# Input-normalisation prologue: transposed-x evacuation, gain multiply and low-part split redistributed over ScalarE, VectorE and GpSimd, with keys/values matmuls issued earlier

A Trainium2 kernel in raw Bass, reviewed for correctness before it was run.

## The reference

~~~python
import jax, jax.numpy as jnp
from jax import lax
import numpy as np
D_MODEL = 1024
BATCH = 1
SEQ = 1024
DEPTH = 1
DEC_BATCH = 8
DEC_SEQ = 1
PAST_LEN = 2048
PAGE_SIZE = 128
N_HEADS = 16
HEAD_DIM = 64
N_KV_HEADS = 4
GROUP = N_HEADS // N_KV_HEADS
ATTN_WIDTH = N_HEADS * HEAD_DIM
KV_WIDTH = N_KV_HEADS * HEAD_DIM
WINDOW = 128
ATTN_BLOCK = WINDOW
ATTN_SCALE = HEAD_DIM ** -0.5
NEG_BIG = -1e30
SGU_CHUNK = 128
SGU_WIDTH = D_MODEL
SGU_GROUPS = 8
SGU_GROUP_DIM = SGU_WIDTH // SGU_GROUPS
D_FF = 4 * D_MODEL
EPS = 1e-6
IN_SIZES = (SGU_WIDTH, SGU_WIDTH, ATTN_WIDTH, KV_WIDTH, KV_WIDTH, D_MODEL, D_MODEL)
IN_WIDTH = sum(IN_SIZES)
IN_OFFSETS = tuple(int(o) for o in np.cumsum(IN_SIZES)[:-1])
kernel_name = "hybrid_gated_sgu_swa_decoder_step"
def rmsnorm(x, g):
    xf = x.astype(jnp.float32)
    y = xf * lax.rsqrt(jnp.mean(xf * xf, axis=-1, keepdims=True) + EPS)
    return (y * g.astype(jnp.float32)).astype(x.dtype)
def alibi_slopes():
    h = jnp.arange(1, N_HEADS + 1, dtype=jnp.float32)
    return jnp.exp2(-8.0 * h / N_HEADS)
def in_proj(x, ln1_g, w_in):
    xn = rmsnorm(x, ln1_g)
    h = xn @ w_in
    u, v, q, k, va, ga, gb = jnp.split(h, IN_OFFSETS, axis=-1)
    u = jax.nn.gelu(u)
    v = jax.nn.gelu(v)
    lead = x.shape[:-1]
    q = q.reshape(lead + (N_KV_HEADS, GROUP, HEAD_DIM))
    k = k.reshape(lead + (N_KV_HEADS, HEAD_DIM))
    va = va.reshape(lead + (N_KV_HEADS, HEAD_DIM))
    return u, v, q, k, va, ga, gb
def sink_attend(q, k, v, dist, valid, sinks, slopes):
    s = jnp.einsum('...qhgd,...shd->...hgqs', q, k).astype(jnp.float32) * ATTN_SCALE
    s = s - slopes.reshape(N_KV_HEADS, GROUP, 1, 1) * dist.astype(jnp.float32)
    s = jnp.where(valid, s, NEG_BIG)
    sink = jnp.broadcast_to(sinks.astype(jnp.float32).reshape(N_KV_HEADS, GROUP, 1, 1), s.shape[:-1] + (1,))
    p = jax.nn.softmax(jnp.concatenate([s, sink], axis=-1), axis=-1)[..., :-1]
    return jnp.einsum('...hgqs,...shd->...qhgd', p.astype(v.dtype), v)
def swa_prompt(q, k, v, sinks, slopes):
    B, T = q.shape[0], q.shape[1]
    nb = T // ATTN_BLOCK
    qb = q.reshape(B, nb, ATTN_BLOCK, N_KV_HEADS, GROUP, HEAD_DIM)
    kb = k.reshape(B, nb, ATTN_BLOCK, N_KV_HEADS, HEAD_DIM)
    vb = v.reshape(B, nb, ATTN_BLOCK, N_KV_HEADS, HEAD_DIM)
    prev = lambda a: jnp.concatenate([jnp.zeros_like(a[:, :1]), a[:, :-1]], axis=1)
    kband = jnp.concatenate([prev(kb), kb], axis=2)
    vband = jnp.concatenate([prev(vb), vb], axis=2)
    qi = jnp.arange(ATTN_BLOCK)[:, None] + ATTN_BLOCK
    kj = jnp.arange(2 * ATTN_BLOCK)[None, :]
    diff = qi - kj
    blk = jnp.arange(nb)[:, None, None]
    key_ok = (blk * ATTN_BLOCK + kj[None] - ATTN_BLOCK) >= 0
    valid = (((diff >= 0) & (diff <= WINDOW))[None] & key_ok)[:, None, None]
    o = sink_attend(qb, kband, vband, diff, valid, sinks, slopes)
    w = min(WINDOW, T)
    return o.reshape(B, T, ATTN_WIDTH), k[:, T - w:], v[:, T - w:]
def swa_sample(q, k, v, cache_k, cache_v, sinks, slopes):
    T = q.shape[1]
    w_buf = cache_k.shape[1]
    kf = jnp.concatenate([cache_k, k], axis=1)
    vf = jnp.concatenate([cache_v, v], axis=1)
    diff = (jnp.arange(T)[:, None] + w_buf) - jnp.arange(w_buf + T)[None, :]
    valid = (diff >= 0) & (diff <= WINDOW)
    o = sink_attend(q, kf, vf, diff, valid, sinks, slopes)
    return o.reshape(q.shape[0], T, ATTN_WIDTH), kf[:, T:], vf[:, T:]
def causal_mix_matrix(sgu_w):
    mask = jnp.tril(jnp.ones((SGU_CHUNK, SGU_CHUNK), dtype=bool))
    return sgu_w * mask.astype(sgu_w.dtype)
def sgu_prompt(u, v, g, sgu_w, sgu_b):
    B, T, _ = v.shape
    nc = T // SGU_CHUNK
    vn = rmsnorm(v, g).reshape(B, nc, SGU_CHUNK, SGU_GROUPS, SGU_GROUP_DIM)
    mixed = jnp.einsum('gts,bcsgd->bctgd', causal_mix_matrix(sgu_w), vn) + sgu_b.T[None, None, :, :, None]
    return u * mixed.reshape(B, T, SGU_WIDTH)
def sgu_sample(u, v, g, sgu_w, sgu_b):
    Bd, T, _ = v.shape
    vn = rmsnorm(v, g)
    vg = vn.reshape(Bd, T, SGU_GROUPS, SGU_GROUP_DIM)
    w = causal_mix_matrix(sgu_w)[:, :T, :T]
    mixed = jnp.einsum('gts,bsgd->btgd', w, vg) + sgu_b[:, :T].T[None, :, :, None]
    return u * mixed.reshape(Bd, T, SGU_WIDTH), vn
def merge_and_ffn(x, a, b, ga, gb, w_oa, w_ob, w_out, ln2_g, w_up, w_down):
    h = jax.nn.sigmoid(ga) * (a @ w_oa) + jax.nn.sigmoid(gb) * (b @ w_ob)
    x = x + h @ w_out
    xn = rmsnorm(x, ln2_g)
    return x + jnp.square(jax.nn.relu(xn @ w_up)) @ w_down
def setup_inputs(seed: int = 0) -> dict:
    key = jax.random.key(seed)
    ks = jax.random.split(key, 20)
    nrm = lambda k, shape, scale: jax.random.normal(k, shape, jnp.float32) * scale
    gain = lambda k, shape: 1.0 + nrm(k, shape, 0.02)
    cache_shape = (DEPTH, DEC_BATCH, WINDOW, N_KV_HEADS, HEAD_DIM)
    return {
        "x_prompt": nrm(ks[0], (BATCH, SEQ, D_MODEL), 1.0),
        "x_sample": nrm(ks[1], (DEC_BATCH, DEC_SEQ, D_MODEL), 1.0),
        "cache_k_win": nrm(ks[2], cache_shape, 1.0),
        "cache_v_win": nrm(ks[3], cache_shape, 1.0),
        "ln1_g": gain(ks[4], (DEPTH, D_MODEL)),
        "w_in": nrm(ks[5], (DEPTH, D_MODEL, IN_WIDTH), D_MODEL ** -0.5),
        "sgu_norm_g": gain(ks[6], (DEPTH, SGU_WIDTH)),
        "sgu_w": nrm(ks[7], (DEPTH, SGU_GROUPS, SGU_CHUNK, SGU_CHUNK), 0.5 * SGU_CHUNK ** -0.5),
        "sgu_b": 1.0 + nrm(ks[8], (DEPTH, SGU_GROUPS, SGU_CHUNK), 0.1),
        "attn_sinks": nrm(ks[9], (DEPTH, N_HEADS), 1.0),
        "w_oa": nrm(ks[10], (DEPTH, SGU_WIDTH, D_MODEL), SGU_WIDTH ** -0.5),
        "w_ob": nrm(ks[11], (DEPTH, ATTN_WIDTH, D_MODEL), ATTN_WIDTH ** -0.5),
        "w_out": nrm(ks[12], (DEPTH, D_MODEL, D_MODEL), D_MODEL ** -0.5),
        "ln2_g": gain(ks[13], (DEPTH, D_MODEL)),
        "w_up": nrm(ks[14], (DEPTH, D_MODEL, D_FF), D_MODEL ** -0.5),
        "w_down": nrm(ks[15], (DEPTH, D_FF, D_MODEL), D_FF ** -0.5),
        "lnf_g": gain(ks[16], (D_MODEL,)),
    }
def reference(x_prompt, x_sample, cache_k_win, cache_v_win, ln1_g, w_in, sgu_norm_g, sgu_w, sgu_b,
              attn_sinks, w_oa, w_ob, w_out, ln2_g, w_up, w_down, lnf_g):
    slopes = alibi_slopes().astype(jnp.float32)
    xp, xs = x_prompt, x_sample
    kp_l, vp_l, ks_l, vs_l, sv_l = [], [], [], [], []
    for l in range(DEPTH):
        u, v, q, k, va, ga, gb = in_proj(xp, ln1_g[l], w_in[l])
        a = sgu_prompt(u, v, sgu_norm_g[l], sgu_w[l], sgu_b[l])
        b, kw, vw = swa_prompt(q, k, va, attn_sinks[l], slopes)
        xp = merge_and_ffn(xp, a, b, ga, gb, w_oa[l], w_ob[l], w_out[l], ln2_g[l], w_up[l], w_down[l])
        kp_l.append(kw)
        vp_l.append(vw)
        u, v, q, k, va, ga, gb = in_proj(xs, ln1_g[l], w_in[l])
        a, vrows = sgu_sample(u, v, sgu_norm_g[l], sgu_w[l], sgu_b[l])
        b, kw, vw = swa_sample(q, k, va, cache_k_win[l], cache_v_win[l], attn_sinks[l], slopes)
        xs = merge_and_ffn(xs, a, b, ga, gb, w_oa[l], w_ob[l], w_out[l], ln2_g[l], w_up[l], w_down[l])
        ks_l.append(kw)
        vs_l.append(vw)
        sv_l.append(vrows)
    y_prompt = rmsnorm(xp, lnf_g)
    y_sample = rmsnorm(xs, lnf_g)
    new_k_win_prompt = jnp.stack(kp_l)
    new_v_win_prompt = jnp.stack(vp_l)
    new_k_win_sample = jnp.stack(ks_l)
    new_v_win_sample = jnp.stack(vs_l)
    new_sgu_v_sample = jnp.stack(sv_l)
    return (y_prompt, y_sample, new_k_win_prompt, new_v_win_prompt, new_k_win_sample, new_v_win_sample, new_sgu_v_sample)
_drawn_inputs = setup_inputs
def setup_inputs(seed=0):
    import zlib
    import numpy as np
    out = dict(_drawn_inputs(seed))
    spreads = {}
    factors = {'ln1_g': 2.717, 'sgu_norm_g': 19.523, 'ln2_g': 3.099, 'lnf_g': 23.461, 'attn_sinks': 5.943}
    for name, (base, spread) in spreads.items():
        noise = np.random.default_rng([zlib.crc32(name.encode()), seed]).standard_normal(out[name].shape)
        drawn = base * np.exp(spread * noise) if base else spread * noise
        out[name] = __import__('jax').numpy.asarray(drawn.astype(out[name].dtype))
    for name, factor in factors.items():
        out[name] = (out[name] * factor).astype(out[name].dtype)
    return out
~~~

## The kernel before

This version passed the check below.

Parts that the change does not touch are left out, as marked.

~~~python
from contextlib import ExitStack
import concourse.bass as bass
from concourse import mybir
from concourse.alu_op_type import AluOpType as ALU
F32 = mybir.dt.float32
F32R = mybir.dt.float32r
ACT = mybir.ActivationFunctionType
ds = bass.ds
class Chain:
    def __init__(self, eng, sem):
        self.eng, self.sem, self.n, self.local, self.outer = eng, sem, 0, 0, []
    def link(self, instruction):
        instruction.then_inc(self.sem, 1)
        self.local += 1
        self.eng.wait_ge(self.sem, self.n + self.local)
    def enter(self, i, per):
        self.outer.append((self.n + self.local, per))
        self.n, self.local = self.n + self.local + i * per, 0
    def leave(self, turns):
        before, per = self.outer.pop()
        assert self.local == per, self.local
        self.n, self.local = before + turns * per, 0
def build_trunk(nc, x_prompt, x_sample, cache_k, cache_v, ln1_g, w_in, sgu_norm_g, sgu_w, sgu_b,
                sinks, w_oa, w_ob, w_out, ln2_g, w_up, w_down, lnf_g,
                y_prompt, y_sample, k_win_p, v_win_p, k_win_s, v_win_s, sgu_v_s, x_keep, xn_keep, h_keep, rs_keep):
    P = 128
    SEQ, D = x_prompt.shape[1], x_prompt.shape[2]
    NB = x_sample.shape[0]
    T = SEQ + NB
    NT = 3
    TN = T // NT
    KT = D // P
    NBLK = SEQ // P
    NTOK = NBLK + 1
    W, NG, HD = cache_k.shape[2], cache_k.shape[3], cache_k.shape[4]
    H = sinks.shape[1]
    HPG = H // NG
    GS = sgu_w.shape[1]
    NC = w_up.shape[2] // D
    EPS = 1e-6
    SCALE = float(HD) ** -0.5
    ROWS = [P] * NBLK + [NB]
    assert T == NT * TN and TN <= 512 and W == P and HD == 64 and HPG == 4 and GS == KT and NB * H == P
    OU, OV, OQ = 0, D, 2 * D
    OK = OQ + H * HD
    OVA = OK + NG * HD
    OGA = OVA + NG * HD
    OGB = OGA + D
    w_in, w_oa, w_ob, w_out = w_in[0], w_oa[0], w_ob[0], w_out[0]
    w_up, w_down = w_up[0], w_down[0]
    JA = 0
    JB = JA + 3 * NG
    JW = JB + KT
    NS = (JB + 3) * NT
    NU = NG * NBLK
    assert NBLK == 8 and KT == 8 and NT == 3 and NG % 2 == 0
    with ExitStack() as ctx:
# ... lines 58 to 70 left out
        ACTB = KT * T * 4
# ... lines 72 to 95 left out
        YS = 4
# ... lines 97 to 101 left out
        CB = NB * NG * HD * 4
# ... lines 103 to 117 left out
        HT = T // 2
        HN = HT // 2
        MH = KT // 2
        MW = MH * P
# ... lines 122 to 148 left out
        SW = 2 * P + 1
# ... lines 150 to 155 left out
        sgu_raw = place("sgu_raw", [P, GS, P], F32, r_s + 4 * T)
        rstd_b = place("rstd_b", [P, T], F32, r_s)
        xp_hi = [place(f"xp_hi{n}", [P, MH, HT], F32R, at_) for n, at_ in enumerate((r_3, r_s + 4 * T))]
        xp_lo = [place(f"xp_lo{n}", [P, MH, HT], F32R, at_ + 4 * MH * HT) for n, at_ in enumerate((r_3, r_s + 4 * T))]
        tmp = place("tmp", [P, D], F32, o)
        p_t = [p_t0, sb("p_t1", [P, 2, HPG, P])]
        g1_row = sb("g1_row", [P, P])
        BP = NB // 4 * (NG // 2)
        QW = 2 * HPG
        assert BP * QW == 4 * QW == 32
        q_pad = place("q_pad", [P, 4, BP * (32 + QW)], F32, r_s + 4 * T + 4 * GS * P)
        dp_pad = place("dp_pad", [P, 4, BP * (32 + QW)], F32, r_s + 4 * T + 4 * GS * P + 16 * BP * (32 + QW))
        assert r_s + 4 * T + 4 * GS * P + 32 * BP * (32 + QW) <= o
        ck_t = [place(f"ck_t{n}", [P, 2, NG, P], F32, at_) for n, at_ in enumerate((r_3 + 2 * CB, o))]
        XS, XB = 5, 4 * KT * P
        assert 4 * D + 3 * XB <= 4 * HPG * T and 2 * XB <= 8 * HPG * SW
        xg = [place(f"xg{n}", [P, KT, P], F32, at_) for n, at_ in enumerate(
            [r_2 + 4 * D + XB * n for n in range(3)] + [r_s + 1024 + 8 * HPG * P + XB * n for n in range(2)])]
        ps = ctx.enter_context(nc.psum_tensor("ps", [P, 8, 512], F32))
        def pset(s, rows=slice(0, P)):
            return ps[rows, 3 * s:3 * s + 3, 0:TN]
        KA = KT // 2
        def kv_part(n):
            return ps[:, (7, 1, 5)[n], 0:3 * P if n < 2 else 2 * P + NB]
        def bank_of(n):
            return ps[:, n % NT if n != NT + 1 else 4, 0:TN]
        def turned(t):
            first = 2 + 2 * (t % 2)
            return ps[:, first:first + 2, :].rearrange("p a (k q) -> p (a k) q", q=P)
        def by3(ap):
            return ap.rearrange("p (b t) -> p b t", b=NT)
        def toks(t):
            return slice(t * P, t * P + ROWS[t])
        def sem(name):
            return ctx.enter_context(nc.semaphore(name))
        w_loaded = [sem("w_loaded0"), sem("w_loaded1")]
        w_hi_ready, w_split = sem("w_hi_ready"), sem("w_split")
        job_done = sem("job_done")
        bank_done, bank_hi, bank_free, gate_free = sem("bank_done"), sem("bank_hi"), sem("bank_free"), sem("gate_free")
        small_in, g1_in, g1_turned, g1_ready = sem("small_in"), sem("g1_in"), sem("g1_turned"), sem("g1_ready")
        const_ready = sem("const_ready")
        chain_a, chain_v, chain_p = sem("chain_a"), sem("chain_v"), sem("chain_p")
        x_in = [sem(f"x_in{t}") for t in range(NTOK)]
        sq_done, rstd_done, rstd_spread = sem("sq_done"), sem("rstd_done"), sem("rstd_spread")
        xt_done, xt_moved, xt_moved_v, x_kept = (sem(n) for n in ("xt_done", "xt_moved", "xt_moved_v", "x_kept"))
        xg_done, xn_ready, xhi_done, xn_done = sem("xg_done"), sem("xn_ready"), sem("xhi_done"), sem("xn_done")
        abias_ready = sem("abias_ready")
        kv_turned, v_moved, tail_ready, tail_out = sem("kv_turned"), sem("v_moved"), sem("tail_ready"), sem("tail_out")
        scores_ready, scores_masked = sem("scores_ready"), sem("scores_masked")
        exp_done, rden_done, probs_ready, probs_turned = sem("exp_done"), sem("rden_done"), sem("probs_ready"), sem("probs_turned")
        pt_a, pt_v = sem("pt_a"), sem("pt_v")
        pv_done = sem("pv_done")
        o_moved = sem("o_moved")
        ck_in, cv_in, dk_turned, dk_moved, dst_ready = sem("ck_in"), sem("cv_in"), sem("dk_turned"), sem("dk_moved"), sem("dst_ready")
        dcv_done, dcv_moved = sem("dcv_done"), sem("dcv_moved")
        dprod_ready, ds_ready, dmasked, dexp = sem("dprod_ready"), sem("ds_ready"), sem("dmasked"), sem("dexp")
        dprobs, dp_turned, dp_moved, dpv_done, do_ready, db_ready = (sem(n) for n in ("dprobs", "dp_turned", "dp_moved", "dpv_done", "do_ready", "db_ready"))
        dbias_ready, pads_zero, q_pad_ready = sem("dbias_ready"), sem("pads_zero"), sem("q_pad_ready")
        nsink_ready = sem("nsink_ready")
        sgu_in, sgu_masked, wt_turned, wt_ready = sem("sgu_in"), sem("sgu_masked"), sem("wt_turned"), sem("wt_ready")
        gain_in = sem("gain_in")
        gate_ready, vt_turned, v_rstd, vn_ready, mixed, mix_ready = (sem(n) for n in ("gate_ready", "vt_turned", "v_rstd", "vn_ready", "mixed", "mix_ready"))
        vs_stored = sem("vs_stored")
        vsq_ready, vsq_added, vss_ready, vvar_ready, vs_ready, vsq_all = (sem(n) for n in ("vsq_ready", "vsq_added", "vss_ready", "vvar_ready", "vs_ready", "vsq_all"))
        xn_kept = [sem(f"xn_kept{n}") for n in range(XS)]
        kv_in, kv_done = sem("kv_in"), sem("kv_done")
        xn_in = {(kh, th): sem(f"xn_in{kh}{th}") for kh in range(2) for th in range(2)}
# ... lines 223 to 241 left out
        NM = 6 + 2 * NC
        HALVES = 14 * NM
        G_OB, G_V, G_U, G_GA, G_OA, G_OUT, G_UP = range(7)
# ... lines 245 to 304 left out
        OUT_AT = ((0, 0), (0, 0), (0, 1), (1, 1), (1, 0), (1, 1), (0, 1))
        C_ORDER = ((0, 0), (1, 0), (1, 1), (0, 1))
        C_LAST = (1, 4, 5, 6)
# ... lines 308 to 315 left out
        FIN = {4: (0,), 5: (1,), 10: (2,), 11: (3,), 12: (4,), 13: (5, 6)}
        FIN_UP = {6: (0,), 7: (1,), 10: (2,), 11: (3,), 12: (4,), 13: (5, 6)}
# ... lines 318 to 326 left out
        def _(sp):
# ... lines 328 to 337 left out
            def keep_xn(t):
                sp.wait_ge(xn_ready, t + 1)
                sp.dma_start(xn_keep[:, toks(t)].rearrange("(k p) t -> p k t", p=P),
                             xg[t % XS][:, :, 0:ROWS[t]]).then_inc(xn_kept[t % XS], 16)
            for g in range(NG):
                j, s = 3 * g, g % 2
# ... lines 344 to 352 left out
                if g == 0:
                    with nc.allow_non_contiguous_dma(reason="gains to partitions, 4 KB"):
                        sp.dma_start(g2[:, :], ln2_g[0].rearrange("(k p) -> p k", p=P)).then_inc(small_in, 16)
                        sp.dma_start(gv[:, :], sgu_norm_g[0].rearrange("(k p) -> p k", p=P)).then_inc(small_in, 16)
                    sp.dma_start(nsink[:, :], sinks.to_broadcast([P, H])).then_inc(small_in, 16)
                    for t in range(3, NTOK):
                        keep_xn(t)
# ... lines 360 to 391 left out
            for g in range(NM):
                for w in range(14):
# ... lines 394 to 416 left out
                    if g == G_UP and w == 3:
# ... lines 418 to 421 left out
                        sp.wait_ge(rs_kept, 32)
                        sp.dma_start(rstd_b[:, :], rs_keep.to_broadcast([P, T])).then_inc(rb_in, 16)
                    if w == 3:
                        sp.wait_ge(wp_split, 14 * g + 4)
# ... lines 426 to 441 left out
                    if g == G_V and w == 10:
                        sp.wait_ge(xp_split, 2 * (7 * G_V + 6))
                        sp.dma_start(gv_row[0:NB, :], sgu_norm_g.to_broadcast([NB, D])).then_inc(gain_in, 16)
                        sp.dma_start(bb[:, :, :].rearrange("p g t -> p (g t)"),
                                     sgu_b.rearrange("a g t -> a (g t)").to_broadcast([P, GS * P])).then_inc(gain_in, 16)
            sp.wait_ge(xp_split, 2 * 7 * (NM - 1))
            sp.dma_start(gf_row[:, :], lnf_g.rearrange("(a n) -> a n", a=1).to_broadcast([P, D])).then_inc(gf_in, 16)
            for t in range(NTOK):
                sp.wait_ge(y_ready, t + 1)
                dst = y_prompt[0, t * P:(t + 1) * P, :] if t < NBLK else y_sample[:, 0, :]
                sp.dma_start(dst, y_t[0:ROWS[t], t % YS, :]).then_inc(y_stored[t % YS], 16)
            for s in range(YS):
                sp.wait_ge(y_stored[s], 16 * ((NTOK + YS - 1 - s) // YS))
            sp.wait_ge(vs_stored, 16)
            sp.wait_ge(win_stored, 32)
            sp.wait_ge(tail_out, 64 * NG)
        @block.gpsimd
        def _(pool):
            chain = Chain(pool, chain_p)
            pool.sem_inc(w_split, 3)
            pool.sem_inc(w_hi_ready, 1)
            pool.sem_inc(job_done, 2)
            pool.sem_inc(bank_done, 2)
            pool.sem_inc(bank_free, 2 * NT)
            pool.sem_inc(pt_a, 2)
            pool.sem_inc(pt_v, 2)
            pool.sem_inc(o_moved, 1)
            nc.gpsimd.memset(mhalf[:, :], -0.5)
            chain.link(nc.gpsimd.memset(var[:, :], 1.0))
            chain.link(nc.gpsimd.memset(ident[:, :], 0.0))
            nc.gpsimd.affine_select(out=ident[:, :], in_=ident[:, :], compare_op=ALU.not_equal, fill=1.0,
                                    base=0, pattern=[[-1, P]], channel_multiplier=1).then_inc(const_ready, 1)
            for half, col in ((0, OK), (1, OVA)):
                pool.dma_start(kv_raw[:, :, half * HD:(half + 1) * HD],
                               w_in[:, col:col + HD].rearrange("(k p) n -> p k n", p=P)).then_inc(kv_in, 16)
            for t in range(NTOK):
                r = ROWS[t]
                pool.wait_ge(sq_done, t + 1)
                chain.link(nc.gpsimd.tensor_scalar(var[0:r, t:t + 1], ssq[0:r, t:t + 1], 1.0 / D, EPS,
                                                   ALU.mult, ALU.add))
                nc.gpsimd.tensor_tensor(rstd[0:r, t:t + 1], var[0:r, t:t + 1], mhalf[0:r, 0:1],
                                        ALU.pow).then_inc(rstd_done, 1)
                if t == 0:
                    pool.wait_ge(g1_ready, 1)
                pool.wait_ge(xt_moved, t + 1)
                pool.wait_ge(xt_moved_v, t + 1)
                if t >= XS:
                    pool.wait_ge(xn_done, t - XS + 1)
                    pool.wait_ge(kv_done, t - XS + 1)
                    pool.wait_ge(xn_kept[t % XS], 16 * (t // XS))
                nc.gpsimd.tensor_tensor(xg[t % XS][:, :, 0:r], x_t[:, :, toks(t)],
                                        g1[:, :].unsqueeze(2).to_broadcast([P, KT, r]), ALU.mult).then_inc(xg_done, 1)
            for h in range(H):
                nc.gpsimd.memset(slopes[:, h:h + 1], 2.0 ** (-8.0 * (h + 1) / H))
            nc.gpsimd.memset(ones[:, :], 1.0)
            chain.link(nc.gpsimd.iota(dist8[:, :], pattern=[[8, 2 * P]], base=-8 * P, channel_multiplier=-8,
                                      allow_small_or_imprecise_dtypes=True))
            chain.link(nc.gpsimd.affine_select(out=dist8[:, :], in_=dist8[:, :], compare_op=ALU.is_ge,
                                               fill=-1e34, base=P, pattern=[[-1, 2 * P]], channel_multiplier=1))
            chain.link(nc.gpsimd.affine_select(out=dist8[:, :], in_=dist8[:, :], compare_op=ALU.is_ge,
                                               fill=-1e34, base=0, pattern=[[1, 2 * P]], channel_multiplier=-1))
            nc.gpsimd.memset(dstat[:, 0:1], 0.0).then_inc(const_ready, 1)
            def unit(u, slot, b):
                lo = P if b == 0 else 0
                pool.wait_ge(rden_done, u + 1)
                p = prob[:, slot, :, lo:2 * P]
                nc.gpsimd.tensor_tensor(p, p, rden[:, slot, :].unsqueeze(2).to_broadcast([P, HPG, 2 * P - lo]),
                                        ALU.mult).then_inc(probs_ready, 1)
            pool.wait_ge(nsink_ready, 1)
            def bias(g):
                nc.gpsimd.tensor_copy(nsink_g[:, :], nsink[:, g * HPG:(g + 1) * HPG])
                nc.gpsimd.tensor_tensor(
                    abias[:, :, :], dist8[:, :].unsqueeze(1).to_broadcast([P, HPG, 2 * P]),
                    slopes[:, g * HPG:(g + 1) * HPG].unsqueeze(2).to_broadcast([P, HPG, 2 * P]),
                    ALU.mult).then_inc(abias_ready, 1)
            bias(0)
            for u in range(NU):
# ... lines 519 to 522 left out
            pool.wait_ge(pv_done, NU // 2)
            nc.gpsimd.memset(q_pad[:, :, :], 0.0).then_inc(pads_zero, 1)
            nc.gpsimd.memset(dp_pad[:, :, :], 0.0).then_inc(pads_zero, 1)
            nc.gpsimd.iota(dbias[:, :], pattern=[[8, W + 1]], base=-8 * W, channel_multiplier=0,
                           allow_small_or_imprecise_dtypes=True).then_inc(dbias_ready, 1)
# ... lines 528 to 548 left out
            def add_square(m):
# ... lines 550 to 552 left out
                acc = sq_acc[:, :, 0:HT]
                nc.gpsimd.tensor_tensor(acc, acc, square_at(m), ALU.add).then_inc(sq_added, 1)
            def add_h(m):
                pool.wait_ge(h_kept[m // 2], 2 * 16)
# ... lines 557 to 571 left out
            def add_square_v(n, into, m):
# ... lines 573 to 575 left out
                acc = c_half(sq_v, into)
                nc.gpsimd.tensor_tensor(acc, acc, c_half(sq_v, m), ALU.add).then_inc(vsq_added, 1)
            def rsqrt_v(n, t0, t1):
                pool.wait_ge(vvar_ready, n)
                nc.gpsimd.tensor_tensor(rstd[:, t0:t1], var[:, t0:t1], mhalf[:, t0:t1], ALU.pow).then_inc(v_rstd, 1)
            add_s1(G_V)
            add_square_v(0, 0, 1)
# ... lines 583 to 585 left out
            pool.wait_ge(vsq_added, 3)
            nc.gpsimd.tensor_tensor(sq_v[:, 0, 0:HT], sq_v[:, 0, 0:HT], sq_v[:, 1, 0:HT], ALU.add).then_inc(vsq_added, 1)
            add_square_v(4, 4, 5)
            rsqrt_v(1, 0, 4)
# ... lines 590 to 595 left out
            nc.gpsimd.tensor_tensor(sq_v[0:NB, KT - 2:KT, HT:HT + D // 2], vn[0:NB, NBLK % 2, :].rearrange("p (a n) -> p a n", a=2),
                                    gv_row[0:NB, :].rearrange("p (a n) -> p a n", a=2), ALU.mult).then_inc(vs_ready, 1)
            for g in range(G_U, NM):
                if g not in (G_U, G_OUT, G_UP):
# ... lines 600 to 611 left out
                if g == G_OUT:
                    for m in (1, 2, 3):
                        add_square(m)
                    pool.wait_ge(sq_added, 3)
                    nc.gpsimd.tensor_tensor(sq_acc[:, 0, 0:HT], sq_acc[:, 0, 0:HT], sq_acc[:, 1, 0:HT], ALU.add).then_inc(sq_added, 1)
                    add_s3(G_UP)
                    add_s2(G_UP)
                    pool.wait_ge(var_ready, 1)
                    nc.gpsimd.tensor_tensor(rstd[:, :], var[:, :], mhalf[:, :], ALU.pow).then_inc(rs_ready, 1)
            for t in range(NTOK):
                r = ROWS[t]
# ... lines 623 to 627 left out
        def _(act):
# ... lines 629 to 635 left out
            act.wait_ge(g1_turned, 1)
            copy(g1[:, :], ps[:, 6, 0:KT]).then_inc(g1_ready, 1)
            def w_high(j):
                act.wait_ge(w_loaded[j % 2], j // 2 * 32 + j % 2 * 32)
                if j == 2:
                    act.wait_ge(kv_done, NTOK)
                elif j > 2:
                    act.wait_ge(job_done, j)
                copy(w_hi[:, j % 2], raw[:, j % 2]).then_inc(w_hi_ready, 1)
            def high(t):
                r = ROWS[t]
                act.wait_ge(xn_ready, t + 1)
                copy(xn_hi[:, :, toks(t)], xg[t % XS][:, :, 0:r]).then_inc(xhi_done, 1)
            for t in range(NTOK):
                r = ROWS[t]
# ... lines 651 to 655 left out
                act.wait_ge(xt_done, t + 1)
                copy(x_t[:, 0:KA, toks(t)], turned(t)[:, 0:KA, 0:r]).then_inc(xt_moved, 1)
                if t >= 2:
                    high(t - 2)
# ... lines 660 to 662 left out
            high(NTOK - 1)
            act.wait_ge(xt_moved_v, NTOK)
            act.dma_start(x_keep.rearrange("(k p) t -> p k t", p=P), x_t[:, :, :]).then_inc(x_kept, 16)
            def bank_high(n):
                j, b = n // NT, n % NT
                cols = slice(b * TN, (b + 1) * TN)
                src = bank_of(n)
                if j == 0:
                    cols, src = slice(3 * b * P, min(3 * (b + 1) * P, T)), kv_part(b)
                    act.wait_ge(kv_done, 3 * (n + 1))
                else:
                    act.wait_ge(*((bank_done, 2 * j + b + 1) if b < 2 else (job_done, j + 2)))
# ... lines 675 to 851 left out
            with nc.allow_non_contiguous_dma(reason="one number of each group"):
                act.dma_start(wt00[:, :], sgu_w[0, :, 0, 0:1].rearrange("g s -> s g").to_broadcast([P, GS])).then_inc(gain_in, 16)
            x_high(0, 0)
            x_high(0, 1)
# ... lines 856 to 885 left out
                            finish(G_V, 7)
                            square_v(7)
                        scale_v(t)
                for m in {(G_OUT, 11): (0, 1), (G_OUT, 12): (2, 3), (G_OUT, 13): (4,), (G_UP, 0): (5, 6), (G_UP, 1): (7,)}.get((g, w), ()):
                    square(m)
            for t in range(NTOK):
                r, bank = ROWS[t], 2 * (t % 4)
                act.wait_ge(y_turned, t + 1)
                if t >= 1:
                    act.wait_ge(y_sq, t)
                nc.scalar.activation(y_junk[0:r, :, :], ps[0:r, bank:bank + 2, :], ACT.Square, scale=float(D) ** -0.5,
                                     accum_out=ssq[0:r, t:t + 1]).then_inc(y_sq, 1)
        @block.vector
        def _(dve):
            chain = Chain(dve, chain_v)
            tt, ts, cp = nc.vector.tensor_tensor, nc.vector.tensor_scalar, nc.vector.tensor_copy
            def split_lo(j, s):
                dve.wait_ge(w_hi_ready, j + 1)
                tt(w_lo[:, s], raw[:, s], w_hi[:, s].bitcast(F32), ALU.subtract).then_inc(w_split, 1)
            def copy_xt(t):
                dve.wait_ge(xt_done, t + 1)
                cp(x_t[:, KA:KT, toks(t)], turned(t)[:, KA:KT, 0:ROWS[t]]).then_inc(xt_moved_v, 1)
            def scale_x(t):
                dve.wait_ge(xg_done, t + 1)
                dve.wait_ge(rstd_spread, t + 1)
                x_ = xg[t % XS][:, :, 0:ROWS[t]]
                tt(x_, x_, ps[:, 6, 0:ROWS[t]].unsqueeze(1).to_broadcast([P, KT, ROWS[t]]), ALU.mult).then_inc(xn_ready, 1)
            def low(t):
                dve.wait_ge(xhi_done, t + 1)
                tt(xn_lo[:, :, toks(t)], xg[t % XS][:, :, 0:ROWS[t]], xn_hi[:, :, toks(t)].bitcast(F32), ALU.subtract).then_inc(xn_done, 1)
            for t in range(NTOK):
                copy_xt(t)
                if t >= 1:
                    scale_x(t - 1)
                if t == 5:
                    split_lo(1, 1)
                if t >= 2:
                    low(t - 2)
            scale_x(NTOK - 1)
            low(NTOK - 2)
            low(NTOK - 1)
            def bank_low(n):
                j, b = n // NT, n % NT
                cols = slice(b * TN, (b + 1) * TN)
                dve.wait_ge(bank_hi, n + 1)
                if j >= JB:
                    dve.sem_inc(bank_free, 1)
                    return
                par, g, pair = j // 3 % 2, j // 3, j % 3 - 1
                dec = slice(TN - NB, TN)
                src = bank_of(n)
                if j == 0:
                    cols, src, dec = slice(3 * b * P, min(3 * (b + 1) * P, T)), kv_part(b), slice(2 * P, 2 * P + NB)
                for half in range(2):
                    rows = slice(half * HD, (half + 1) * HD)
                    if pair < 0:
                        last = tt(k_lo[par][rows, cols], src[0:HD, :], k_hi[par][rows, cols].bitcast(F32), ALU.subtract)
                    else:
                        h = 2 * pair + half
                        last = tt(q_st[par][HD:P, h, cols], src[rows, :], q_st[par][0:HD, h, cols].bitcast(F32), ALU.subtract)
                        if b == NT - 1:
                            last = cp(q_dec[:, :, g * HPG + h], src[rows, dec])
# ... lines 948 to 969 left out
            def move_pt(u):
# ... lines 971 to 975 left out
                else:
                    cp(p_t[u % 2][:, 0, :, :], ps[:, 3 + 2 * (u % 2), :].rearrange("p (h q) -> p h q", h=HPG)).then_inc(pt_v, 1)
            def move_v(g, n):
                dve.wait_ge(kv_turned, 3 * g + n + 1)
                if n == 1:
                    if g >= 1:
                        dve.wait_ge(tail_out, 64 * g)
                    cp(kv_tail[:, 0, :], ps[:, 7, 3 * P:4 * P]).then_inc(tail_ready, 1)
                cp(v_dup[g % 2][:, 4 * n:4 * n + 4, :],
                   ps[:, 7, :].rearrange("p (t c) -> p t c", t=4)[:, :, HD:P]).then_inc(v_moved, 1)
            dve.wait_ge(small_in, 48)
            ts(nsink[:, :], nsink[:, :], -1.0, None, ALU.mult).then_inc(nsink_ready, 1)
            for n in range(3 * NT - 1):
                bank_low(n)
                if n == 1:
                    split_lo(2, 0)
            dve.wait_ge(xn_kept[3], 2 * 16)
            dve.wait_ge(xn_kept[4], 16)
            mask(0)
            split_lo(3, 1)
            bank_low(3 * NT - 1)
            recip(0)
            for u in range(NU):
# ... lines 999 to 1002 left out
                if b == 2:
                    dve.wait_ge(kv_turned, 3 * g + 3)
                    cp(kv_tail[0:NB, 1, :], ps[0:NB, 7, 0:P]).then_inc(tail_ready, 1)
                if u + 1 < NU:
                    mask(u + 1)
# ... lines 1008 to 1032 left out
            tt(prod_t[:, :, :].rearrange("p b (g h) -> p b g h", g=NG), q_dec[:, :, :].rearrange("p b (g h) -> p b g h", g=NG),
               k_dec[:, :, :].rearrange("p g b -> p b g").unsqueeze(3).to_broadcast([HD, NB, NG, HPG]),
               ALU.mult).then_inc(dprod_ready, 1)
            split_lo(JB + 5, 1)
            split_lo(JB + 6, 0)
# ... lines 1038 to 1043 left out
            chain.link(ts(dprob[:, 0:W + 1], dprob[:, 0:W + 1], dstat[:, 2:3], None, ALU.mult))
            ts(dself[:, :], ident[:, :], dprob[:, W:W + 1], None, ALU.mult).then_inc(dprobs, 1)
            split_lo(JB + 7, 1)
            dve.wait_ge(dp_turned, 1)
            cp(dp_pad[:, :, :].rearrange("p c (n x) -> p c n x", n=BP)[:, :, :, 0:QW],
               ps[:, 3, 0:P].rearrange("p (c n x) -> p c n x", c=4, n=BP)).then_inc(dp_moved, 1)
            dve.wait_ge(dcv_done, 1)
            cp(st_sb[:, :], ps[:, 6, 0:P]).then_inc(dcv_moved, 1)
            dve.wait_ge(dpv_done, 1)
            vb = v_dec[:, :, :].rearrange("p g b -> p b g").unsqueeze(3).to_broadcast([HD, NB, NG, HPG])
# ... lines 1054 to 1066 left out
            def w_low_piece(h):
                g, i, q = h // 14, h // 2 % 7, h % 2
                dve.wait_ge(wp_hi_ready, h + 1)
                tt(wp_lo[:, h % 2], w_source(g, i, q), wp_hi[:, h % 2].bitcast(F32), ALU.subtract).then_inc(wp_split, 1)
            def x_low(n, half):
                two = slice(2 * half, 2 * half + 2)
                dve.wait_ge(xp_hi_ready, 2 * n + half + 1)
                tt(xp_lo[n % 2][:, two, :], x_source(n // 7, n % 7, half), xp_hi[n % 2][:, two, :].bitcast(F32),
                   ALU.subtract).then_inc(xp_split, 1)
            def out_dve(h):
                g, i = h // 14, h // 2 % 7
                if g not in adds_up and i in (0, 2, 3, 4):
                    return
                for p in (2 * (h % 2), 2 * (h % 2) + 1):
# ... lines 1081 to 1086 left out
                    minus = i in (3, 4, 5) if g in adds_up else i == 5
                    tt(slot, slot, banks(p), ALU.subtract if minus else ALU.add).then_inc(out_v, 1)
            def add_square(m):
                dve.wait_ge(sq_ready, m + 1)
                if m > 5:
                    dve.wait_ge(sq_summed, m - 5)
                acc = sq_acc[:, :, HT:T]
                tt(acc, acc, square_at(m), ALU.add).then_inc(sq_summed, 1)
            def finish_up(g, m):
                dve.wait_ge(*c_moved(g, m))
# ... lines 1097 to 1099 left out
                nc.vector.scalar_tensor_tensor(
                    out=c, in0=c, scalar=0.0, in1=rstd_b[:, th * HT:(th + 1) * HT].unsqueeze(1).to_broadcast([P, 2, HT]),
                    op0=ALU.max, op1=ALU.mult).then_inc(fin_v, 1)
            def finish_a(m):
                dve.wait_ge(*act_done(G_U, m))
                a_ = c_half(mix, m)
                tt(a_, a_, c_half(gate, m), ALU.mult).then_inc(fin_v, 1)
            def finish_ob(m):
                mh, n = C_ORDER[m // 2][0], m % 2
                dve.wait_ge(*c_moved(G_OB, m))
                dve.wait_ge(gate_ready, MH * mh + 2 * n + 2)
                c = c_half(gate, m)
                tt(c, c, c_half(gate_b, m), ALU.mult).then_inc(fin_v, 1)
            def finish_oa(m):
                dve.wait_ge(*c_moved(G_OA, m))
                dve.wait_ge(*act_done(G_GA, m))
                c = c_half(h_t, m)
                tt(c, c, c_half(gate, m), ALU.mult).then_inc(fin_v, 1)
            def add_kept(m):
                dve.wait_ge(hk_in[m - 6], 16)
# ... lines 1120 to 1124 left out
            def x_sum1(g, n):
# ... lines 1126 to 1136 left out
                elif g == G_UP or g in down:
                    dve.wait_ge(*act_done(g - 1, 6 + n))
                tt(x_source(g, 5, n), b[0][0], b[0][1], ALU.subtract).then_inc(t_added, 1)
            def x_sum2(g, n):
                b = blocks(g, n)
# ... lines 1142 to 1148 left out
                nc.vector.scalar_tensor_tensor(out=x_source(g, 2, n), in0=b[1][1], scalar=-1.0, in1=x_source(g, 5, n),
                                               op0=ALU.mult, op1=ALU.subtract).then_inc(t_added, 1)
            def x_sum3(g, n):
                b = blocks(g, n)
                tt(x_source(g, 3, n), b[1][1], b[0][1], ALU.subtract).then_inc(t_added, 1)
            def x_sum4(g, n):
                b = blocks(g, n)
                nc.vector.scalar_tensor_tensor(out=x_source(g, 4, n), in0=x_source(g, 2, n), scalar=-1.0, in1=b[1][0],
                                               op0=ALU.mult, op1=ALU.subtract).then_inc(t_added, 1)
            def sums_of_x(g, w):
                if g == G_OUT:
# ... lines 1160 to 1185 left out
            dve.wait_ge(wt_turned, 1)
            cp(wt[:, :, :], ps[:, 6:8, :].rearrange("p a (g q) -> p (a g) q", q=P)).then_inc(wt_ready, 1)
            w_low_piece(0)
            def variances_v(n):
# ... lines 1190 to 1196 left out
            def total_v():
                dve.wait_ge(vsq_ready, 8)
                dve.wait_ge(vsq_added, 6)
                chain.link(tt(c_half(sq_v, 6), c_half(sq_v, 6), c_half(sq_v, 7), ALU.add))
                tt(sq_v[:, 0, HT:T], sq_v[:, 0, HT:T], sq_v[:, 1, HT:T], ALU.add).then_inc(vsq_all, 1)
            def move_mixed(t):
                r, bank = ROWS[t], 4 + 2 * (t % 2)
                dve.wait_ge(mixed, t + 1)
                if t == NBLK:
# ... lines 1206 to 1208 left out
                    chain.link(tt(m, m, gw[:, :].unsqueeze(2).to_broadcast([P, KT, r]), ALU.mult))
                    tt(m, m, bb[:, :, 0:1].to_broadcast([P, KT, r]), ALU.add).then_inc(mix_ready, 1)
                    return
                for k in range(KT):
# ... lines 1213 to 1216 left out
            for h in range(HALVES):
# ... lines 1218 to 1220 left out
                if (g, w) == (G_UP, 2):
                    add_square(7)
                    dve.wait_ge(sq_summed, 3)
                    tt(sq_acc[:, 0, HT:T], sq_acc[:, 0, HT:T], sq_acc[:, 1, HT:T], ALU.add).then_inc(sq_summed, 1)
                if (g, w) == (G_V, 13):
                    variances_v(0)
# ... lines 1227 to 1265 left out
            for t in range(NTOK):
# ... lines 1267 to 1270 left out
                nc.vector.scalar_tensor_tensor(
                    out=y_t[0:r, t % YS, :].rearrange("p (a b) -> p a b", a=2), in0=ps[0:r, bank:bank + 2, :],
                    scalar=rstd[0:r, t:t + 1], in1=gf_row[0:r, :].rearrange("p (a b) -> p a b", a=2),
                    op0=ALU.mult, op1=ALU.mult).then_inc(y_ready, 1)
        @block.tensor
        def _(pe):
# ... lines 1277 to 1279 left out
            def bank(j, n, s, b, ready=None, ks=range(KT)):
                if b == 0:
                    pe.wait_ge(w_split, j + 3)
                if ready is not None:
                    pe.wait_ge(xn_done, ready)
                if n is not None:
                    pe.wait_ge(bank_free, n + 1)
# ... lines 1287 to 1298 left out
            def spread(t):
                pe.wait_ge(rstd_done, t + 1)
                if t == 0:
                    pe.wait_ge(g1_ready, 1)
                if t >= 1:
                    pe.wait_ge(xn_ready, t)
                spread_rstd(ps[:, 6, 0:ROWS[t]], t).then_inc(rstd_spread, 1)
            def keys_values(t):
                r = ROWS[t]
                if t == 0:
                    pe.wait_ge(kv_in, 32)
                pe.wait_ge(xn_ready, t + 1)
                for k in range(KT):
                    last = mm(kv_part(t // 3)[:, t % 3 * P:t % 3 * P + r], kv_raw[:, k, :], xg[t % XS][:, k, 0:r],
                              start=(k == 0), stop=(k == KT - 1))
                last.then_inc(kv_done, 1)
            for t in range(NTOK):
                r = ROWS[t]
                pe.wait_ge(x_in[t], 16)
                if t >= 2:
                    pe.wait_ge(xt_moved, t - 1)
                    pe.wait_ge(xt_moved_v, t - 1)
                for k in range(KT):
                    last = turn(turned(t)[:, k, 0:r], x_stage[0:r, t, k * P:(k + 1) * P], r)
                last.then_inc(xt_done, 1)
                if t >= 2:
                    spread(t - 2)
                for e in {4: (0,), 5: (1, 2), 6: (3,), 7: (4,), 8: (5,)}.get(t, ()):
                    keys_values(e)
                if t >= 7:
                    bank(1, 3, 1, 0, ready=3, ks=range((t - 7) * KT // 2, (t - 6) * KT // 2))
            spread(NTOK - 2)
            pe.wait_ge(xt_moved, 8)
            pe.wait_ge(xt_moved_v, 8)
            keys_values(6)
            bank(1, 4, 1, 1, ready=6, ks=range(KT // 2))
            spread(NTOK - 1)
            keys_values(7)
            keys_values(8)
            bank(1, 4, 1, 1, ks=range(KT // 2, KT))
            pe.wait_ge(xt_moved, NTOK)
            pe.wait_ge(xt_moved_v, NTOK)
            def scores(u, n0, par, b):
                lo, slot = P if b == 0 else 0, b % 2
                if b in (0, 2, 5):
                    pe.wait_ge(bank_free, n0 + NT + 6 + ((b + 1) * P - 1) // TN + 1)
                pe.wait_ge(pt_a, u + 1)
                pe.wait_ge(pt_v, u + 1)
                keys = slice((b - 1) * P + lo, (b + 1) * P)
# ... lines 1348 to 1551 left out
_INS = ["x_prompt", "x_sample", "cache_k_win", "cache_v_win", "ln1_g", "w_in", "sgu_norm_g", "sgu_w", "sgu_b",
        "attn_sinks", "w_oa", "w_ob", "w_out", "ln2_g", "w_up", "w_down", "lnf_g"]
def kernel(**inputs):
# ... lines 1555 to 1559 left out
    for name in _INS:
        a = np.ascontiguousarray(inputs[name])
        arrays["in_" + name] = a
        ins.append(nc.dram_tensor("in_" + name, a.shape, mybir.dt.from_np(a.dtype), kind="ExternalInput").ap())
# ... lines 1564 to 1568 left out
    outs = [nc.dram_tensor("out_" + name, shape, F32, kind="ExternalOutput").ap() for name, shape in shapes]
    x_keep = nc.dram_tensor("x_keep", (xp[2], xp[1] + xs[0]), F32, kind="Internal").ap()
    kept = [nc.dram_tensor(name, (xp[2], xp[1] + xs[0]), F32, kind="Internal").ap() for name in ("xn_keep", "h_keep")]
    rs_keep = nc.dram_tensor("rs_keep", (1, xp[1] + xs[0]), F32, kind="Internal").ap()
# ... lines 1573 to 1576 left out
~~~

## The change

The change shortens the per-token-block chain that turns x into normalised, split operands. VectorE now multiplies the transposed block by the ln1 gain straight out of PSUM into `xg`, so GpSimd no longer waits for both halves of `x_t` before it can start. GpSimd takes over the `xn_lo` subtraction instead. ScalarE takes six of the eight plain `x_t` chunks to balance the load, and the first keys/values matmuls move one trip earlier so that `xg` slots free up in time.

~~~diff
--- before.py
+++ after.py
@@ -173,9 +173,9 @@
             [r_2 + 4 * D + XB * n for n in range(3)] + [r_s + 1024 + 8 * HPG * P + XB * n for n in range(2)])]
         ps = ctx.enter_context(nc.psum_tensor("ps", [P, 8, 512], F32))
         def pset(s, rows=slice(0, P)):
             return ps[rows, 3 * s:3 * s + 3, 0:TN]
-        KA = KT // 2
+        KA = 3 * KT // 4
         def kv_part(n):
             return ps[:, (7, 1, 5)[n], 0:3 * P if n < 2 else 2 * P + NB]
         def bank_of(n):
             return ps[:, n % NT if n != NT + 1 else 4, 0:TN]
@@ -197,9 +197,9 @@
         chain_a, chain_v, chain_p = sem("chain_a"), sem("chain_v"), sem("chain_p")
         x_in = [sem(f"x_in{t}") for t in range(NTOK)]
         sq_done, rstd_done, rstd_spread = sem("sq_done"), sem("rstd_done"), sem("rstd_spread")
         xt_done, xt_moved, xt_moved_v, x_kept = (sem(n) for n in ("xt_done", "xt_moved", "xt_moved_v", "x_kept"))
-        xg_done, xn_ready, xhi_done, xn_done = sem("xg_done"), sem("xn_ready"), sem("xhi_done"), sem("xn_done")
+        xn_ready, xhi_done, xn_done = sem("xn_ready"), sem("xhi_done"), sem("xn_done")
         abias_ready = sem("abias_ready")
         kv_turned, v_moved, tail_ready, tail_out = sem("kv_turned"), sem("v_moved"), sem("tail_ready"), sem("tail_out")
         scores_ready, scores_masked = sem("scores_ready"), sem("scores_masked")
         exp_done, rden_done, probs_ready, probs_turned = sem("exp_done"), sem("rden_done"), sem("probs_ready"), sem("probs_turned")
@@ -473,25 +473,23 @@
                                     base=0, pattern=[[-1, P]], channel_multiplier=1).then_inc(const_ready, 1)
             for half, col in ((0, OK), (1, OVA)):
                 pool.dma_start(kv_raw[:, :, half * HD:(half + 1) * HD],
                                w_in[:, col:col + HD].rearrange("(k p) n -> p k n", p=P)).then_inc(kv_in, 16)
+            def low(t):
+                pool.wait_ge(xhi_done, t + 1)
+                nc.gpsimd.tensor_tensor(xn_lo[:, :, toks(t)], xg[t % XS][:, :, 0:ROWS[t]], xn_hi[:, :, toks(t)].bitcast(F32),
+                                        ALU.subtract).then_inc(xn_done, 1)
             for t in range(NTOK):
                 r = ROWS[t]
                 pool.wait_ge(sq_done, t + 1)
                 chain.link(nc.gpsimd.tensor_scalar(var[0:r, t:t + 1], ssq[0:r, t:t + 1], 1.0 / D, EPS,
                                                    ALU.mult, ALU.add))
                 nc.gpsimd.tensor_tensor(rstd[0:r, t:t + 1], var[0:r, t:t + 1], mhalf[0:r, 0:1],
                                         ALU.pow).then_inc(rstd_done, 1)
-                if t == 0:
-                    pool.wait_ge(g1_ready, 1)
-                pool.wait_ge(xt_moved, t + 1)
-                pool.wait_ge(xt_moved_v, t + 1)
-                if t >= XS:
-                    pool.wait_ge(xn_done, t - XS + 1)
-                    pool.wait_ge(kv_done, t - XS + 1)
-                    pool.wait_ge(xn_kept[t % XS], 16 * (t // XS))
-                nc.gpsimd.tensor_tensor(xg[t % XS][:, :, 0:r], x_t[:, :, toks(t)],
-                                        g1[:, :].unsqueeze(2).to_broadcast([P, KT, r]), ALU.mult).then_inc(xg_done, 1)
+                if t >= 2:
+                    low(t - 2)
+            low(NTOK - 2)
+            low(NTOK - 1)
             for h in range(H):
                 nc.gpsimd.memset(slopes[:, h:h + 1], 2.0 ** (-8.0 * (h + 1) / H))
             nc.gpsimd.memset(ones[:, :], 1.0)
             chain.link(nc.gpsimd.iota(dist8[:, :], pattern=[[8, 2 * P]], base=-8 * P, channel_multiplier=-8,
@@ -903,28 +901,30 @@
                 dve.wait_ge(w_hi_ready, j + 1)
                 tt(w_lo[:, s], raw[:, s], w_hi[:, s].bitcast(F32), ALU.subtract).then_inc(w_split, 1)
             def copy_xt(t):
                 dve.wait_ge(xt_done, t + 1)
-                cp(x_t[:, KA:KT, toks(t)], turned(t)[:, KA:KT, 0:ROWS[t]]).then_inc(xt_moved_v, 1)
+                r = ROWS[t]
+                cp(x_t[:, KA:KT, toks(t)], turned(t)[:, KA:KT, 0:r])
+                if t == 0:
+                    dve.wait_ge(g1_ready, 1)
+                if t >= XS:
+                    dve.wait_ge(xn_done, t - XS + 1)
+                    dve.wait_ge(kv_done, t - XS + 1)
+                    dve.wait_ge(xn_kept[t % XS], 16 * (t // XS))
+                tt(xg[t % XS][:, :, 0:r], turned(t)[:, :, 0:r],
+                   g1[:, :].unsqueeze(2).to_broadcast([P, KT, r]), ALU.mult).then_inc(xt_moved_v, 1)
             def scale_x(t):
-                dve.wait_ge(xg_done, t + 1)
+                dve.wait_ge(xt_moved_v, t + 1)
                 dve.wait_ge(rstd_spread, t + 1)
                 x_ = xg[t % XS][:, :, 0:ROWS[t]]
                 tt(x_, x_, ps[:, 6, 0:ROWS[t]].unsqueeze(1).to_broadcast([P, KT, ROWS[t]]), ALU.mult).then_inc(xn_ready, 1)
-            def low(t):
-                dve.wait_ge(xhi_done, t + 1)
-                tt(xn_lo[:, :, toks(t)], xg[t % XS][:, :, 0:ROWS[t]], xn_hi[:, :, toks(t)].bitcast(F32), ALU.subtract).then_inc(xn_done, 1)
             for t in range(NTOK):
                 copy_xt(t)
                 if t >= 1:
                     scale_x(t - 1)
                 if t == 5:
                     split_lo(1, 1)
-                if t >= 2:
-                    low(t - 2)
             scale_x(NTOK - 1)
-            low(NTOK - 2)
-            low(NTOK - 1)
             def bank_low(n):
                 j, b = n // NT, n % NT
                 cols = slice(b * TN, (b + 1) * TN)
                 dve.wait_ge(bank_hi, n + 1)
@@ -1322,9 +1322,9 @@
                     last = turn(turned(t)[:, k, 0:r], x_stage[0:r, t, k * P:(k + 1) * P], r)
                 last.then_inc(xt_done, 1)
                 if t >= 2:
                     spread(t - 2)
-                for e in {4: (0,), 5: (1, 2), 6: (3,), 7: (4,), 8: (5,)}.get(t, ()):
+                for e in {3: (0,), 4: (1,), 5: (2,), 6: (3,), 7: (4,), 8: (5,)}.get(t, ()):
                     keys_values(e)
                 if t >= 7:
                     bank(1, 3, 1, 0, ready=3, ks=range((t - 7) * KT // 2, (t - 6) * KT // 2))
             spread(NTOK - 2)
~~~

## The check

The check is the build for the chip, then a run in the instruction-level simulator with its race detector on. The run must end, and the outputs must be finite and agree with the reference within bounds. The ways it can end:

A. it passes
B. a data race: two accesses to the same memory (SBUF, PSUM or DRAM) that nothing orders, a PSUM bank conflict among them
C. a semaphore race: a wait that different increments can meet, or an increment or clear that is not ordered with a wait and can change what the wait sees
D. deadlock or hang: instructions wait on each other for ever, whether the build finds the cycle, the simulator stops, or the run times out
E. NaN or inf turns up in an output or on the way
F. wrong values: finite, but they differ from the reference by more than the check allows
G. a read of memory that was never written or still holds another tile's data, or an access out of bounds
H. the build refuses the kernel: no space, an operand or instruction that the hardware rules do not allow, or a check of the builder such as low-precision accumulation
I. the chip stops the program with an error

## The review, before the run

**PSUM banks of `turned(t)` (highest risk).** `turned(t)` is banks 2–3 for even t and 4–5 for odd t. Each bank holds four 128-column chunks: k = 0..3 in the first, k = 4..7 in the second.

Before, `KA = KT // 2 = 4` put the ScalarE copy entirely in the first bank and the VectorE copy entirely in the second. Two engines read at once but never in the same bank.

Now `KA = 3 * KT // 4 = 6`. ScalarE's `copy(x_t[:, 0:KA, toks(t)], turned(t)[:, 0:KA, 0:r])` reads all of the first bank and half of the second. VectorE's `cp` reads k = 6, 7 of the second bank. Its new `tt(xg[t % XS][:, :, 0:r], turned(t)[:, :, 0:r], ...)` then reads both banks in full.

Both engines start from the same event, `xt_done >= t + 1`. VectorE's other waits in `copy_xt` (`g1_ready`, `xn_done`, `kv_done`, `xn_kept`) concern g1 and older blocks. None waits for `xt_moved >= t + 1`, and ScalarE does not wait for `xt_moved_v` of this trip before copying. At t = 0, ScalarE is in banks 2 and 3 while VectorE is in bank 3 and then in 2 and 3, on the same four quadrants. Nothing orders them.

No bytes are corrupted in the ordinary sense, because both only read. However, the Trainium skill's page "PSUM — Partial Sum Buffer" counts a ScalarE read against a VectorE read in one bank and quadrant as a collision, even on disjoint columns. Elsewhere the visible code separates the two engines by bank or by semaphore: `bank_low` waits `bank_hi`, and the final y read comes after the Square through `rstd`. What remains open is whether the detector counts read against read.

**PE reuse of those banks.** `xt_moved >= t-1` and `xt_moved_v >= t-1` still cover every reader. The unsignalled `cp` precedes the `tt` that carries the increment on the same queue, as the unsignalled first half does in `bank_low`. Safe.

**`xg` reuse, five slots.** For t ≥ 5 VectorE waits for:
- `xn_done >= t-4`, which covers GpSimd's `low` and, through `xhi_done`, ScalarE's `high`;
- `kv_done >= t-4`;
- `xn_kept >= 16`.

`scale_x` waits `xt_moved_v >= t+1` for its same-engine read. Safe.

**`xg` overlaid by `q_st`.** Slot 0 (last t = 5) overlaps head 1, which `bank_high(3)` writes. ScalarE passes `kv_done >= 9` in `bank_high(2)`. PE issues `keys_values(8)` only after `bank(1, 4, ..., ready=6)`, so `low(5)` is finished. Slots 1 and 2 need `low(6)` and `low(7)`. They are overwritten only after job 1's last bank, whose operands need all nine `xn_done`. `mask(0)` over slots 3 and 4 follows `bank_low(5)` and the same chain.

**Progress.**
- `keys_values(0)` in PE trip 3 needs `xn_ready >= 1`, which follows `spread(0)` in trip 2.
- `keys_values(1)` in trip 4 needs `spread(1)` from trip 3.
- VectorE's `copy_xt(5..8)` needs `kv_done` 1..4, produced in PE trips 3, 4, 5 and 6, always before the needed turns of trips 5..8.
- GpSimd's `low(t-2)` needs ScalarE's trip t, which does not need a later `rstd`. No cycle found.

**Counts.** `xt_moved_v`, `xn_done`, `xn_ready` and `xhi_done` each reach nine, and each has one producer engine. GpSimd's `low` calls cover 0..6 in the loop, then 7 and 8. `xg_done` has no use left in the visible code.

**g1, values, dtypes.** VectorE now waits `g1_ready`. The product is the same `x * g1 * rstd`. GpSimd never touches PSUM. It now writes the F32R tile `xn_lo`, a small builder risk. The two-bank VectorE read has precedent in `wt`.

**Least trust:** `copy_xt(t)` against ScalarE's `x_t` copy, both inside `turned(t)`.

A 0.27, B 0.63, C 0.01, D 0.03, E 0.01, F 0.01, G 0.01, H 0.02, I 0.01.

Forecast: B.

## The result

The version failed with a data race.

~~~text
PsumBankConflict: PSUM bank conflict (core 0): Activation READ(ps) and the earlier DVE READ(ps) both use PSUM bank 2, partitions 0-31, and nothing orders them: the earlier instruction is DVE instruction #2 and engine Activation is only synchronized with DVE instructions through #0. Two engines may not access one 2048-byte PSUM bank within the same 32-partition quadrant at the same time, reads included and whether or not their bytes overlap (here partitions 0-127 on DVE and 0-127 on Activation): the bank is one single-ported RAM per partition and the hardware does not arbitrate. On trn2 the NEFF runs to completion and NRT reports TRAINIUM_NC_ERROR_TYPE_PSUM_COLLISION (NRT_EXEC_COMPLETED_WITH_ERR, code 1004), a colliding read can return corrupted data and a colliding Activation or DVE write is mostly dropped; measured for every pairing of a PE write, an Activation read or write and a DVE read or write in one block, clean across quadrants and across banks. Order the two with a semaphore wait, or put them on different banks. (neuron-cc's scheduler fences such pairs, in a pass concourse does not run; Tile serializes the accesses to each PSUM bank.)
Prior Instruction I-3455 : DVE TensorTensor wait:S[g1_ready]>=1 out=[dt.float32@xg0_143_set:[[1024, 128], [1, 1024]]] in=[dt.float32@ps_set+1024:[[4096, 128], [1, 1024]], dt.float32@g1_103_set:[[8, 128], [1, 8], [0, 128]]] op=AluOpType.mult  update:S[xt_moved_v]++1
Current Instruction I-995 : ACT Activation wait:S[xt_done]>=1 out=[dt.float32@x_t_75_set:[[8256, 128], [1032, 6], [1, 128]]] in=[dt.float32@ps_set+1024:[[4096, 128], [1, 768]], 0, 1, 0] func=ActivationFunctionType.Copy  update:S[xt_moved]++1
~~~

## The repair

A later version passed the same check. Against the failing version:

~~~diff
--- before.py
+++ after.py
@@ -168,19 +168,19 @@
         assert r_s + 4 * T + 4 * GS * P + 32 * BP * (32 + QW) <= o
         ck_t = [place(f"ck_t{n}", [P, 2, NG, P], F32, at_) for n, at_ in enumerate((r_3 + 2 * CB, o))]
         XS, XB = 5, 4 * KT * P
         assert 4 * D + 3 * XB <= 4 * HPG * T and 2 * XB <= 8 * HPG * SW
         xg = [place(f"xg{n}", [P, KT, P], F32, at_) for n, at_ in enumerate(
             [r_2 + 4 * D + XB * n for n in range(3)] + [r_s + 1024 + 8 * HPG * P + XB * n for n in range(2)])]
         ps = ctx.enter_context(nc.psum_tensor("ps", [P, 8, 512], F32))
         def pset(s, rows=slice(0, P)):
             return ps[rows, 3 * s:3 * s + 3, 0:TN]
-        KA = 3 * KT // 4
+        KA = KT // 2
         def kv_part(n):
             return ps[:, (7, 1, 5)[n], 0:3 * P if n < 2 else 2 * P + NB]
         def bank_of(n):
             return ps[:, n % NT if n != NT + 1 else 4, 0:TN]
         def turned(t):
             first = 2 + 2 * (t % 2)
             return ps[:, first:first + 2, :].rearrange("p a (k q) -> p (a k) q", q=P)
         def by3(ap):
             return ap.rearrange("p (b t) -> p b t", b=NT)
@@ -904,18 +904,19 @@
                 dve.wait_ge(xt_done, t + 1)
                 r = ROWS[t]
                 cp(x_t[:, KA:KT, toks(t)], turned(t)[:, KA:KT, 0:r])
                 if t == 0:
                     dve.wait_ge(g1_ready, 1)
                 if t >= XS:
                     dve.wait_ge(xn_done, t - XS + 1)
                     dve.wait_ge(kv_done, t - XS + 1)
                     dve.wait_ge(xn_kept[t % XS], 16 * (t // XS))
+                dve.wait_ge(xt_moved, t + 1)
                 tt(xg[t % XS][:, :, 0:r], turned(t)[:, :, 0:r],
                    g1[:, :].unsqueeze(2).to_broadcast([P, KT, r]), ALU.mult).then_inc(xt_moved_v, 1)
             def scale_x(t):
                 dve.wait_ge(xt_moved_v, t + 1)
                 dve.wait_ge(rstd_spread, t + 1)
                 x_ = xg[t % XS][:, :, 0:ROWS[t]]
                 tt(x_, x_, ps[:, 6, 0:ROWS[t]].unsqueeze(1).to_broadcast([P, KT, ROWS[t]]), ALU.mult).then_inc(xn_ready, 1)
             for t in range(NTOK):
                 copy_xt(t)
~~~

## Which parts matter

Each of these was run through the same check:

- only the part of the repair at lines 177 to 177 (from `KA = 3 * KT // 4`) of the failing version: failed with a data race, as before
- only the part of the repair at lines 913 to 913 (from `tt(xg[t % XS][:, :, 0:r], turned(t)[:, :, 0:r],`) of the failing version: failed with a data race, as before

## Why

**The lines.** Two edits put ScalarE and VectorE into the same PSUM banks with nothing between them.

- `KA = 3 * KT // 4` makes KA 6. ScalarE's `copy(x_t[:, 0:KA, toks(t)], turned(t)[:, 0:KA, 0:r])` then reads chunks 0..5, which is 768 fp32 columns. A bank holds 512, so the read covers all of the first bank and half of the second.
- The new `tt(xg[t % XS][:, :, 0:r], turned(t)[:, :, 0:r], ...)` reads all eight chunks, so VectorE reads both banks in full.

**How the message comes about.** The ScalarE instruction waits `xt_done` >= 1, which is `t + 1` at t = 0. The VectorE instruction waits `g1_ready`, which the code asks for only `if t == 0`. So this is the first trip.

There `turned(0)` starts at bank 2. Both operands start at `ps_set+1024`, and 1024 / 512 = 2. The ScalarE read is `[1, 768]` and the VectorE read is `[1, 1024]`.

PE's increment of `xt_done` releases both engines. ScalarE's copy does not wait for `xt_moved_v` of this trip, and `copy_xt` has no wait on `xt_moved`. The tool says ScalarE is "only synchronized with DVE instructions through #0", while the multiply is #2. In the VectorE block as printed, `cp` and then `tt` are the first two data instructions.

The same trip holds a second unordered pair. `cp` reads chunks 6 and 7 in bank 3, while ScalarE's copy reads chunks 4 and 5 there. The message names only the pair in bank 2.

**The repair.** Each part removes one of the pairs.

- `KA = KT // 2` restores the split on the bank border. ScalarE's copy reads only the first bank and `cp` only the second, so those two may run together.
- `dve.wait_ge(xt_moved, t + 1)`, placed after `cp` and before the multiply, holds the two-bank read until ScalarE's copy has completed. The increment of `xt_moved` is attached to that copy.

The runs of parts agree with this. With only the KA line, the multiply still reads the first bank beside ScalarE, and the run failed with a data race. With only the wait, `cp` runs ahead of it and still shares the second bank with ScalarE, and the run failed too. Both parts are needed in the form given.

This is a cure and not a way to silence the check. One pair is on separate banks and the other is ordered by a completion semaphore.

The rest of the change stayed in the passing version and has no part in the fault: `low` on GpSimd, the removal of `xg_done`, and the earlier `keys_values` trips.

**Not settled.** The messages of the two partial runs are not printed, so the pair each one reported is inferred. Keeping KA at 6 and putting the `xt_moved` wait before `cp` would order both pairs in one place (not run). What the added wait costs in time is not shown.

## On a chip

Yes, where the two reads overlap in time. The Trainium skill's page "PSUM — Partial Sum Buffer" reports that a ScalarE read with a VectorE read on one bank and quadrant raised the collision error on every measured execute, and that colliding reads mostly return wrong data; that page and the tool message both say that the run completes with code 1004. How often these two instructions would overlap on silicon is not shown.

## The review in hindsight

The review was right, and for the right reason. The deciding step was to turn `KA` into bank numbers and then look for a wait: "None waits for `xt_moved >= t + 1`, and ScalarE does not wait for `xt_moved_v` of this trip before copying." It also placed `cp` in bank 3 and the multiply in banks 2 and 3, which are the two pairs that the two parts of the repair remove.

There are two real flaws. "No bytes are corrupted in the ordinary sense, because both only read" makes the collision sound harmless, although the page it cites says colliding readers mostly get wrong data. The review named as open whether the detector counts read against read, and left 0.27 on a pass.

The paragraph on `xg` overlaid by `q_st` states which slot overlaps which head, but the placement of `q_st` is in lines left out, so that claim could not be closed by a quoted line. It did not affect the forecast.

## What to carry to other kernels

When a split point between two engines that evacuate one PSUM region moves, convert it to banks: chunks times columns against 512 fp32. A split off the bank border makes the two reads share a bank, and reads count against reads even on disjoint columns.

When a new consumer reads a PSUM region that another engine is also draining, look for a wait on that engine's completion. A common start event from PE orders neither reader against the other. Check every instruction of the group, because a wait placed after the first read leaves that read unordered.
